# Finer-grained hand-offs between ScalarE, VectorE and TensorE in the stick-breaking and forgetting attention heads: per-bank softplus, suffix-sum matmuls and value weighing

A Trainium2 kernel in raw Bass, reviewed for correctness before it was run.

## The reference

~~~python
import jax, jax.numpy as jnp
from jax import lax
import numpy as np
D_MODEL = 1024
BATCH = 1
SEQ = 512
DEPTH = 1
HEAD_DIM = 64
N_HEADS_SB = 8
N_HEADS_FOX = 8
D_SB = N_HEADS_SB * HEAD_DIM
D_FOX = N_HEADS_FOX * HEAD_DIM
D_MIX = D_SB + D_FOX
D_IN = 3 * D_SB + 3 * D_FOX + N_HEADS_FOX
D_FF = 2816
D_PLE = 256
BLOCK_Q = 128
EPS = 1e-6
FFN_RES_WEIGHT = 0.5
FORGET_BIAS_INIT = 3.0
kernel_name = "hybrid_stickbreak_fox_macaron_block"
def rms_norm(x, g):
    xf = x.astype(jnp.float32)
    y = xf * lax.rsqrt(jnp.mean(xf * xf, axis=-1, keepdims=True) + EPS)
    return (y * g.astype(jnp.float32)).astype(x.dtype)
def swiglu(h, w_gate, w_up, w_down):
    return (jax.nn.silu(h @ w_gate) * (h @ w_up)) @ w_down
def split_heads(t, n_heads):
    b, s, _ = t.shape
    return t.reshape(b, s, n_heads, HEAD_DIM).transpose(0, 2, 1, 3)
def merge_heads(t):
    b, h, s, d = t.shape
    return t.transpose(0, 2, 1, 3).reshape(b, s, h * d)
def stick_breaking_block(q_blk, k_pre, v_pre, q_start):
    n_q = q_blk.shape[2]
    n_k = k_pre.shape[2]
    z = jnp.einsum('bhqd,bhkd->bhqk', q_blk.astype(jnp.float32), k_pre.astype(jnp.float32)) * (HEAD_DIM ** -0.5)
    t_idx = q_start + jnp.arange(n_q)[:, None]
    s_idx = jnp.arange(n_k)[None, :]
    causal = s_idx < t_idx
    log_1m_beta = jnp.where(causal, jax.nn.log_sigmoid(-z), 0.0)
    tail = lax.cumsum(log_1m_beta, axis=3, reverse=True) - log_1m_beta
    a = jnp.where(causal, jnp.exp(jax.nn.log_sigmoid(z) + tail), 0.0)
    return jnp.einsum('bhqk,bhkd->bhqd', a, v_pre.astype(jnp.float32))
def forgetting_block(q_blk, k_pre, v_pre, fcum_q, fcum_k, q_start):
    n_q = q_blk.shape[2]
    n_k = k_pre.shape[2]
    logits = jnp.einsum('bhqd,bhkd->bhqk', q_blk.astype(jnp.float32), k_pre.astype(jnp.float32)) * (HEAD_DIM ** -0.5)
    logits = logits + fcum_q[..., :, None] - fcum_k[..., None, :]
    t_idx = q_start + jnp.arange(n_q)[:, None]
    s_idx = jnp.arange(n_k)[None, :]
    logits = jnp.where(s_idx <= t_idx, logits, -jnp.inf)
    w = jax.nn.softmax(logits, axis=-1)
    return jnp.einsum('bhqk,bhkd->bhqd', w, v_pre.astype(jnp.float32))
def token_mixer(h, w_in, b_forget, sb_group_g, fox_group_g, w_out):
    b, s, _ = h.shape
    proj = h @ w_in
    o = np.cumsum([0, D_SB, D_SB, D_SB, D_FOX, D_FOX, D_FOX, N_HEADS_FOX])
    q_sb = split_heads(proj[..., o[0]:o[1]], N_HEADS_SB)
    k_sb = split_heads(proj[..., o[1]:o[2]], N_HEADS_SB)
    v_sb = split_heads(proj[..., o[2]:o[3]], N_HEADS_SB)
    q_fx = split_heads(proj[..., o[3]:o[4]], N_HEADS_FOX)
    k_fx = split_heads(proj[..., o[4]:o[5]], N_HEADS_FOX)
    v_fx = split_heads(proj[..., o[5]:o[6]], N_HEADS_FOX)
    f_logit = proj[..., o[6]:o[7]].astype(jnp.float32) + b_forget.astype(jnp.float32)
    fcum = lax.cumsum(jax.nn.log_sigmoid(f_logit), axis=1).transpose(0, 2, 1)
    outs_sb, outs_fx = [], []
    for i in range(s // BLOCK_Q):
        s0 = i * BLOCK_Q
        s1 = s0 + BLOCK_Q
        outs_sb.append(stick_breaking_block(q_sb[:, :, s0:s1], k_sb[:, :, :s1], v_sb[:, :, :s1], s0))
        outs_fx.append(forgetting_block(q_fx[:, :, s0:s1], k_fx[:, :, :s1], v_fx[:, :, :s1],
                                        fcum[:, :, s0:s1], fcum[:, :, :s1], s0))
    o_sb = merge_heads(jnp.concatenate(outs_sb, axis=2))
    o_fx = merge_heads(jnp.concatenate(outs_fx, axis=2))
    merged = jnp.concatenate([rms_norm(o_sb, sb_group_g), rms_norm(o_fx, fox_group_g)], axis=-1)
    return merged.astype(h.dtype) @ w_out
def setup_inputs(seed: int = 0) -> dict:
    key = jax.random.key(seed)
    ks = iter(jax.random.split(key, 32))
    def dense(shape, fan_in):
        return jax.random.normal(next(ks), (DEPTH,) + shape, jnp.float32) * (fan_in ** -0.5)
    def gain(dim):
        return 1.0 + 0.02 * jax.random.normal(next(ks), (DEPTH, dim), jnp.float32)
    inp = {}
    inp["x"] = jax.random.normal(next(ks), (BATCH, SEQ, D_MODEL), jnp.float32)
    inp["p"] = jax.random.normal(next(ks), (DEPTH, BATCH, SEQ, D_PLE), jnp.float32)
    inp["ffn1_pre_g"] = gain(D_MODEL)
    inp["ffn1_w_gate"] = dense((D_MODEL, D_FF), D_MODEL)
    inp["ffn1_w_up"] = dense((D_MODEL, D_FF), D_MODEL)
    inp["ffn1_w_down"] = dense((D_FF, D_MODEL), D_FF)
    inp["ffn1_post_g"] = gain(D_MODEL)
    inp["mix_pre_g"] = gain(D_MODEL)
    inp["w_in"] = dense((D_MODEL, D_IN), D_MODEL)
    inp["b_forget"] = FORGET_BIAS_INIT + 0.5 * jax.random.normal(next(ks), (DEPTH, N_HEADS_FOX), jnp.float32)
    inp["sb_group_g"] = gain(D_SB)
    inp["fox_group_g"] = gain(D_FOX)
    inp["w_out"] = dense((D_MIX, D_MODEL), D_MIX)
    inp["mix_post_g"] = gain(D_MODEL)
    inp["ffn2_pre_g"] = gain(D_MODEL)
    inp["ffn2_w_gate"] = dense((D_MODEL, D_FF), D_MODEL)
    inp["ffn2_w_up"] = dense((D_MODEL, D_FF), D_MODEL)
    inp["ffn2_w_down"] = dense((D_FF, D_MODEL), D_FF)
    inp["ffn2_post_g"] = gain(D_MODEL)
    inp["ple_pre_g"] = gain(D_MODEL)
    inp["w_ple_gate"] = dense((D_MODEL, D_MODEL), D_MODEL)
    inp["w_ple_proj"] = dense((D_PLE, D_MODEL), D_PLE)
    inp["ple_post_g"] = gain(D_MODEL)
    return inp
def reference(x, p, ffn1_pre_g, ffn1_w_gate, ffn1_w_up, ffn1_w_down, ffn1_post_g,
              mix_pre_g, w_in, b_forget, sb_group_g, fox_group_g, w_out, mix_post_g,
              ffn2_pre_g, ffn2_w_gate, ffn2_w_up, ffn2_w_down, ffn2_post_g,
              ple_pre_g, w_ple_gate, w_ple_proj, ple_post_g):
    for i in range(DEPTH):
        f1 = swiglu(rms_norm(x, ffn1_pre_g[i]), ffn1_w_gate[i], ffn1_w_up[i], ffn1_w_down[i])
        x = x + FFN_RES_WEIGHT * rms_norm(f1, ffn1_post_g[i])
        m = token_mixer(rms_norm(x, mix_pre_g[i]), w_in[i], b_forget[i],
                        sb_group_g[i], fox_group_g[i], w_out[i])
        x = x + rms_norm(m, mix_post_g[i])
        f2 = swiglu(rms_norm(x, ffn2_pre_g[i]), ffn2_w_gate[i], ffn2_w_up[i], ffn2_w_down[i])
        x = x + FFN_RES_WEIGHT * rms_norm(f2, ffn2_post_g[i])
        gate = jax.nn.sigmoid(rms_norm(x, ple_pre_g[i]) @ w_ple_gate[i])
        e = gate * (p[i] @ w_ple_proj[i])
        x = x + rms_norm(e, ple_post_g[i])
    return x
_drawn_inputs = setup_inputs
def setup_inputs(seed=0):
    import zlib
    import numpy as np
    out = dict(_drawn_inputs(seed))
    spreads = {}
    factors = {'ffn1_pre_g': 3.938,
     'ffn1_post_g': 5.565,
     'mix_pre_g': 3.333,
     'sb_group_g': 23.919,
     'fox_group_g': 24.442,
     'mix_post_g': 12.32,
     'ffn2_pre_g': 24.019,
     'ffn2_post_g': 37.685,
     'ple_pre_g': 33.9,
     'ple_post_g': 24.111}
    for name, (base, spread) in spreads.items():
        noise = np.random.default_rng([zlib.crc32(name.encode()), seed]).standard_normal(out[name].shape)
        drawn = base * np.exp(spread * noise) if base else spread * noise
        out[name] = __import__('jax').numpy.asarray(drawn.astype(out[name].dtype))
    for name, factor in factors.items():
        out[name] = (out[name] * factor).astype(out[name].dtype)
    return out
~~~

## The kernel before

This version passed the check below.

Parts that the change does not touch are left out, as marked.

~~~python
import concourse.bass as bass
from concourse import mybir
from contextlib import ExitStack
P = 128
SEQ = 512
D = 1024
DC = D // P
FF = 2816
FC = FF // P
HEADS = 8
HD = 64
TILES = HEADS // 2
D_PLE = 256
TB = SEQ // P
EPS = 1e-6
MASKED = -1e30
GAINS = [("ffn1_pre_g", 8), ("ffn1_post_g", 8), ("mix_pre_g", 8), ("sb_group_g", 4), ("fox_group_g", 4),
         ("mix_post_g", 8), ("ffn2_pre_g", 8), ("ffn2_post_g", 8), ("ple_pre_g", 8)]
GAIN_AT = {}
GAIN_ROWS = 0
for _name, _rows in GAINS:
    GAIN_AT[_name] = GAIN_ROWS
    GAIN_ROWS += _rows
SLOTS = 4
STEP_UNITS = 8
STEPS = FC // 2
PLAIN = 3
UP_UNITS = PLAIN * STEP_UNITS
FAST = STEPS - PLAIN
BLOCKS = 7
DOWN_UNITS = 2 * FC
TILE_UNITS = 12
PARTS = DC
PAIR_UNITS = 3
OUT_UNITS = PARTS + PAIR_UNITS * (DC // 2)
EARLY = 6
TAIL_STEPS = 2
BODY_STEPS = STEPS - TAIL_STEPS
TAIL_UNITS = 4 * TAIL_STEPS
PLE_UNITS = 20
U_UP = [0, UP_UNITS + DOWN_UNITS + TILES * TILE_UNITS + OUT_UNITS]
U_DOWN = [u + UP_UNITS for u in U_UP]
U_MIX = U_DOWN[0] + DOWN_UNITS
U_OUT = U_MIX + TILES * TILE_UNITS
U_PAIR = U_OUT + PARTS
PAIR_ORDER = [(0, 0), (1, 0), (0, 1), (0, 2), (1, 1), (1, 2), (2, 0), (2, 1), (2, 2), (3, 0), (3, 1), (3, 2)]
UNITS = U_DOWN[1] + DOWN_UNITS
K_G1, K_T1, K_T2, K_T3, K_G2, K_T4, K_U2 = range(BLOCKS)
SUM_T1, SUM_T3, SUM_T2, SUM_T4 = range(1, 5)
BLOCK_SUM = {K_T1: SUM_T1, K_T2: SUM_T2, K_T3: SUM_T3, K_T4: SUM_T4}
RAW_G1, RAW_U1, RAW_U2, RAW_G2 = range(4)
BLOCK_RAW = [RAW_G1, RAW_G1, RAW_G1, RAW_U1, RAW_G2, RAW_G1, RAW_U2]
BLOCK_BANK = [0, 1, 3, 2, 0, 2, 1]
RING = [0, 1, 2, 3, 4, 5, 1, 2, 0, 3, 4, 1, 2, 5]
RING_FREE = [18, 20, 22, 24, 22, 24]
X_SUM = [4, 9, 11, 10, 8, 8, 12]
X_PARTS = 8 + 4 + BLOCKS
# ... lines 58 to 62 left out
ALIAS_ROW = 28
HID_ROWS = [(36, 38), (18, 42)]
def ple_low_row(i):
    return i + (20 if i < 16 else 24)
MIX_PAIRS = [(3, 4), (2, 5), (0, 1)]
MIX_FIRST = [(2, 0), (2, 1), (2, 2), (3, 0), (3, 1), (3, 2), (0, 2), (0, 1), (1, 2), (0, 0), (1, 0), (1, 1)]
MIX_BANK = [0, 1, 7, 4, 6, 5]
Z_AT = {0: (0, 0, 512), 3: (1, 0, 128), 1: (1, 128, 384), 2: (2, 0, 256)}
Z_BANKS = [[0], [3, 1], [2]]
Z_W = [512, 512, 256]
Z_COLS = sum(Z_W)
PART_BANKS = [[(4,), (7, 4), (4,)], [(7,), (4, 0), (1,)]]
PART_AT = [[(0,), (1, 2), (3,)], [(4,), (5, 6), (7,)]]
PART_ROW = [2, 3, 4, 5, 6, 7, 0, 1]
EVICTED = PARTS - 2
T_PART = [2, 5]
BANK4_FREE = {2: 1, 3: 3, 5: 4}
L_AT = {3: (0, 0, 512), 2: (1, 0, 384), 0: (1, 384, 128), 1: (2, 0, 256)}
PROJ_BANK = [5, 6, 7, 4, 5]
E_AHEAD = [0, 1, 2]
E_AHEAD_BANK = [5, 6, 7]
E_REST = [3, 4, 5, 6, 7]
GATE_BANK = [5, 6, 7, 4] * 2
XT_BANK = [1, 2, 3, 0] * 2
LAST_COLS = [slice(0, 256), slice(256, 512)]
LAST_BANK = 5
HALVES = [slice(0, 256), slice(256, 512)]
X_PIECES = [(0, 1), (1, 2), (2, 4), (4, 6), (6, 8)]
X_PIECE = [i for i, (first, end) in enumerate(X_PIECES) for _ in range(first, end)]
N_FFN1_PRE, N_FFN1_POST, N_MIX_PRE, N_SB, N_FOX, N_MIX_POST, N_FFN2_PRE, N_FFN2_POST, N_PLE_PRE = range(9)
SQ_AT = [0, 8, 17, 25, 29, 33, 42, 50, 59, 67]
ADD_AT = [0, 7, 12, 19, 23, 27, 32, 39, 44, 51]
SUM_AT = [0, 1, 3, 4, 5, 6, 8, 9, 11, 12]
HALVED = [N_FFN1_POST, N_FFN2_POST]
ORDER = [range(8), [4, 5, 6, 7, 0, 1, 2, 3], range(8), range(8)]
FIRST_THREE = [(0, 0), (0, 1), (1, 0)]
SECOND_AHEAD = [(), (), (0,), (1, 2), (3,), (4,), (5, 6), (7,)]
# ... lines 100 to 105 left out
def build(nc, t, out):
    f32, f32r = mybir.dt.float32, mybir.dt.float32r
    ALU, ACT, AX = mybir.AluOpType, mybir.ActivationFunctionType, mybir.AxisListType.X
    MUL, ADD, SUB, MAX, MIN = ALU.mult, ALU.add, ALU.subtract, ALU.max, ALU.min
    def ds(start, size):
        return bass.ds(start, size)
    with ExitStack() as ctx:
        def sb(name, shape, dt=f32):
            return ctx.enter_context(nc.sbuf_tensor(name, shape, dt))
        def sem(name):
            return ctx.enter_context(nc.semaphore(name))
# ... lines 117 to 145 left out
        def pair(ap):
            return ap.rearrange("p r n -> p (r n)")
        def over_rows(first, count):
            return over[:, first - ALIAS_ROW:first - ALIAS_ROW + count, :]
        xc = [[big[:, 2 * BLOCKS * part + 2 * j:2 * BLOCKS * part + 2 * j + 2, :].rearrange("p r (c n) -> p (r c) n", n=2 * P)
# ... lines 151 to 154 left out
        TOK = [slice(0, 2 * P), slice(2 * P, SEQ)]
# ... lines 156 to 177 left out
        pt_r = [wide[:, 2 + i, :] for i in range(2)]
        def ple_row(part, i):
            if isinstance(i, int):
                row = ple_low_row(i) if part else i
# ... lines 182 to 190 left out
        e_dram = nc.dram_tensor("e_ahead", (len(E_AHEAD), P, SEQ), f32)
# ... lines 192 to 203 left out
        bank = [ctx.enter_context(nc.psum_tensor(f"bank{i}", [P, SEQ], f32)) for i in range(8)]
        Z, O_BANK, G_BANK, L_BANKS, T_BANK = bank[0:3], bank[3], bank[4], [bank[5], bank[6]], bank[7]
        LAST_Y = [bank[7], bank[2]]
        PT_BANKS = [L_BANKS[1], L_BANKS[0], T_BANK]
# ... lines 208 to 256 left out
        def _(sp):
# ... lines 258 to 376 left out
            def double_fx(tile):
# ... lines 378 to 380 left out
                for hh in range(2):
# ... lines 382 to 385 left out
                    sp.dma_start(plain(q_aug[hh][halves[hh], :]), plain(qf_both[hh][halves[hh], :])).then_inc(fx_doubled[hh], 16)
                    sp.dma_start(plain(q_aug[hh][first:first + 2, :]), plain(f4[hd:hd + 33:32, :])).then_inc(fx_doubled[hh], 16)
                    sp.dma_start(plain(k_aug[hh][first + 32:first + 34, :]),
                                 plain(f4[64 + hd:64 + hd + 33:32, :])).then_inc(fx_doubled[hh], 16)
# ... lines 390 to 421 left out
            for i, c in enumerate(LAST_COLS):
                sp.wait_ge(out_ready, 2 * TB + i)
                sp.dma_start(out[0, SEQ - P:SEQ, 512 + c.start:512 + c.stop], sig[3][:, c]).then_inc(out_stored[3], 16)
            for i in range(4):
# ... lines 426 to 472 left out
        CONSTS, IDENT = 10, 4
        def gate_bank(r, c):
            return bank[LAST_BANK if c.start else GATE_BANK[r]]
        def w_slot(p, slot, first, size=P):
            return w_r[:, p, slot, first:first + size]
        def v_source(kind):
            return (T_BANK, O_BANK)[kind][:, :].rearrange("p (s h d) -> p s h d", s=TB, h=2)
        @block.scalar
        def _(act):
# ... lines 482 to 503 left out
            def factor(n, slot, s_bank, count, half=0, c=slice(0, SEQ)):
                act.wait_ge(summed, SUM_AT[n] + half + 1)
                act.activation(rms[:, slot, c], s_bank[:, c], ACT.Ln, bias=eps_col[:, :], scale=1.0 / count).then_inc(ln_done, 1)
                act.wait_ge(ln_done, SUM_AT[n] + half + 1)
                act.activation(rms[:, slot, c], rms[:, slot, c], ACT.Exp, scale=-0.5).then_inc(rms_ready, 1)
            def factor_halves(n, banks):
                for h, c in enumerate(HALVES):
                    factor(n, 0, banks[h], D, h, c)
            def prep(stage, n, gain, used, between=None):
# ... lines 513 to 515 left out
                for i, k in enumerate(ORDER[stage]):
                    for h, c in enumerate(HALVES if i == 0 else (slice(0, SEQ),)):
                        act.wait_ge(x_ready, updated(stage, 0) - 1 + h if i == 0 else updated(stage, i))
                        act.activation(xg[:, 0, k, c], xT[:, k, c], ACT.Copy, scale=gains[:, g + k:g + k + 1]).then_inc(xg_hi, 1)
                    squares(n, i, xT[:, k, :])
                    if between:
# ... lines 522 to 691 left out
            def qk_split(tile, kind):
                first = isinstance(tile, int) and tile == 0
                act.wait_ge(hold_ready, (2, 4)[kind] if first else 6 * tile + 3 * kind)
                q, k, cq = ((q_both, k_twice, 0), (qf_both, kf_twice, 3))[kind]
                for hh in range(2):
                    act.activation(q[hh][halves[hh], :], hold[halves[hh], cq, :], ACT.Copy).then_inc(qk_hi, 1)
                    act.activation(k[hh][halves[hh], :], hold[halves[hh], cq + 1, :], ACT.Copy).then_inc(qk_hi, 1)
            def v_split(tile, kind):
                act.wait_ge(v_t, 2 * tile + kind + 1)
                act.activation(v_r[kind][:, :, :, 0, :], v_source(kind), ACT.Copy).then_inc(v_hi, 1)
            def softplus(hd):
                for b in range(3):
                    e = el[:, 512 * b:512 * b + Z_W[b]]
                    act.wait_ge(z_done, 3 * hd + b + 1)
                    act.activation(e, Z[b][:, 0:Z_W[b]], ACT.Abs).then_inc(absz, 1)
                    act.wait_ge(absz, 3 * hd + b + 1)
                    act.activation(e, e, ACT.Exp, scale=-1.0).then_inc(exp_z, 1)
                    act.wait_ge(exp_z, 3 * hd + b + 1)
                    act.activation(e, e, ACT.Ln, bias=1.0).then_inc(lnz, 1)
                for b in range(3):
                    c = slice(512 * b, 512 * b + Z_W[b])
                    act.wait_ge(sp_full, 3 * hd + b + 1)
                    act.activation(sp_r[0][:, c], spf[:, c], ACT.Copy).then_inc(sp_hi, 1)
            def mixer_start():
                for j in range(EARLY, 9):
                    ahead(U_MIX, 0, TILE_UNITS, j)
                    if j == 7:
                        factor(N_MIX_PRE, 0, bank[2], D)
                    if j == EARLY:
                        act.wait_ge(wf_zero, 1)
                        act.wait_ge(wf_loaded, 16)
                        act.activation(wf_part[0], wf_raw, ACT.Copy).then_inc(wf_hi, 1)
                act.sem_inc(a_exp, 1)
                qk_split(0, 0)
                act.wait_ge(f4_ready, 1)
                act.wait_ge(b_loaded, 16)
                act.activation(fa, fz, ACT.Abs, bias=b_col[:, :]).then_inc(f_act, 1)
                act.wait_ge(f_act, 1)
                act.activation(fa, fa, ACT.Exp, scale=-1.0).then_inc(f_act, 1)
                act.wait_ge(f_act, 2)
                act.activation(fa, fa, ACT.Ln, bias=1.0).then_inc(f_act, 1)
                ahead(U_MIX, 0, TILE_UNITS, 9)
                qk_split(0, 1)
# ... lines 735 to 737 left out
                act.wait_ge(f_act, 4)
                act.activation(f4[64:64 + HEADS, :], plain(f4[0:HEADS, :]), ACT.Copy, scale=-1.0).then_inc(f_act, 1)
                act.wait_ge(f_step, 5)
                act.activation(f4[96:96 + HEADS, :], plain(f4[32:32 + HEADS, :]), ACT.Copy, scale=-1.0).then_inc(f_act, 1)
                softplus(0)
                ahead(U_MIX, 0, TILE_UNITS, 10)
                ahead(U_MIX, 0, TILE_UNITS, 11)
            def mixer_tile(j, more):
                for hh in range(2):
# ... lines 747 to 759 left out
                    def softmax_exp(i, b):
# ... lines 761 to 763 left out
                        act.wait_ge(neg_max, 4 * hd + (1, 3, 3, 4)[i])
                        act.activation(pr[:, first:first + w], src, ACT.Exp, bias=stat[:, 0, b:b + 1],
                                       accum_out=stat[:, 1, b:b + 1]).then_inc(p_exp, 1)
                    if hh == 0:
                        v_split(j, 0)
                        v_split(j, 1)
                        if not more:
                            unit(0)
                    for i, b in enumerate((3, 2, 0)):
                        softmax_exp(i, b)
                    if hh == 1 and more:
                        unit(0)
                        unit(1)
                    act.wait_ge(tri_done, hd + 1)
                    for b in range(3):
                        c = slice(512 * b, 512 * b + Z_W[b])
                        act.activation(el[:, c], Z[b][:, 0:Z_W[b]], ACT.Exp).then_inc(a_exp, 1)
                        act.wait_ge(a_exp, 3 * hd + b + 2)
                        act.activation(sp_r[0][:, c], el[:, c], ACT.Copy).then_inc(a_hi, 1)
                    softmax_exp(3, 1)
                    if hh == 0 and more:
                        unit(0)
                        unit(1)
                    if hh == 1 and not more:
                        unit(0)
                    unit(2)
                    unit(3)
                    if hh == 1 and more:
                        qk_split(j + 1, 0)
                    def out_copy(kind):
                        act.wait_ge(o_done, 2 * hd + kind + 2)
                        act.activation(o_sum[halves[hh], kind, :], O_BANK[halves[0], :], ACT.Copy).then_inc(o_half, 1)
                    def out_hi(kind, gain):
                        if hh == 0:
# ... lines 798 to 800 left out
                        act.activation(oT[0][:, ds(j + 4 * kind, 1), :], o_sum[:, kind, :].unsqueeze(1), ACT.Copy,
                                       scale=g).then_inc(o_hi, 1)
                        act.wait_ge(added, ADD_AT[N_SB] + 2 * j + kind)
                        act.activation(o_sq, o_sum[:, kind, :], ACT.Square).then_inc(squared, 1)
# ... lines 805 to 842 left out
            def first_hi(k):
                g = GAIN_AT["ffn1_pre_g"]
                act.wait_ge(x_loaded[X_PIECE[k]], 16)
                if k == 0:
                    act.wait_ge(gains_loaded, 16)
                act.activation(xg[:, 0, k, :], xT[:, k, :], ACT.Copy, scale=gains[:, g + k:g + k + 1]).then_inc(xg_hi, 1)
            def first_square(k):
                squares(N_FFN1_PRE, k, xT[:, k, :])
# ... lines 851 to 908 left out
            act.wait_ge(summed, SUM_AT[N_PLE_PRE] + 1)
            act.activation(cols[:, 0, :], bank[0][:, 0:TB], ACT.Ln, bias=eps_col[:, :], scale=1.0 / D).then_inc(pre_ln, 1)
            act.wait_ge(pre_ln, 1)
            act.activation(cols[:, 0, :], cols[:, 0, :], ACT.Exp, scale=-0.5).then_inc(pre_ready, 1)
            act.wait_ge(pre_ready, 1)
            act.preload_act_table_set("sigmoid_and_others")
# ... lines 915 to 917 left out
            for b in range(TB):
                last = b == TB - 1
                def sigmoid(r, c=slice(0, SEQ), done=0):
# ... lines 921 to 923 left out
                    act.activation(sig[r % 4][:, c], gate_bank(r, c)[:, c], ACT.Sigmoid,
                                   scale=cols[:, 0, b:b + 1]).then_inc(sig_done, 1)
                def square(r):
                    half = r % 2
# ... lines 928 to 943 left out
                act.wait_ge(post_sum, b + 1)
                act.activation(cols[:, 3, b:b + 1], cols[:, 3, b:b + 1], ACT.Ln, bias=eps_col[:, :], scale=1.0 / D).then_inc(post_ln, 1)
                act.wait_ge(post_ln, b + 1)
                act.activation(cols[:, 3, b:b + 1], cols[:, 3, b:b + 1], ACT.Exp, scale=-0.5).then_inc(post_ready, 1)
        @block.vector
        def _(dve):
            def lo_of(at, slot):
                dve.wait_ge(w_hi, at)
                dve.tensor_tensor(w_slot(1, slot, 0, 4 * P), w_raw[:, slot, :], plain(w_slot(0, slot, 0, 4 * P)),
                                  SUB).then_inc(w_lo, 1)
            def ahead(base, i, stride, j):
                if isinstance(i, int) and base + stride * i + j + SLOTS >= UNITS:
# ... lines 956 to 979 left out
            def low(stage, i, gain):
                g = GAIN_AT[gain]
                k = ORDER[stage][i]
                for h, c in enumerate(HALVES if i == 0 else (slice(0, SEQ),)):
                    dve.wait_ge(xg_hi, 9 * stage + h if i == 0 else x_at(stage, i))
                    dve.scalar_tensor_tensor(xg[:, 1, k, c], xT[:, k, c], gains[:, g + k:g + k + 1],
                                             plain(xg[:, 0, k, c]), MUL, SUB).then_inc(xg_lo, 1)
            def into_x(stage, n, gain, source, pre_gain, between=None):
                g = GAIN_AT[gain]
# ... lines 989 to 1017 left out
            def block_split_lo(f, q, k):
                n = BLOCKS * q + k
                place = RING[n % len(RING)]
                dve.wait_ge(block_hi, BLOCKS * FAST * f + n + 1)
                dve.tensor_tensor(ring[1][place], raw_set[q % 2][BLOCK_RAW[k]], plain(ring[0][place]), SUB).then_inc(block_lo, 1)
            def add_block(f, q, into, other, loaded):
                raw = raw_set[q % 2]
# ... lines 1025 to 1038 left out
            def x_part(f, i):
# ... lines 1040 to 1044 left out
                elif i == DC:
                    dve.wait_ge(x_sum, at + DC)
                    if f == 1:
                        dve.wait_ge(ahead_stored, 16 * len(E_AHEAD))
                    dve.tensor_tensor(xs[K_T1], xn[:, 4:8, TOK[1]], xn[:, 0:4, TOK[1]], SUB).then_inc(x_sum, 1)
                elif i == DC + 1:
                    dve.tensor_tensor(xs[K_T3], xn[:, 0:4, TOK[0]], xn[:, 0:4, TOK[1]], SUB).then_inc(x_sum, 1)
                elif i == DC + 2:
                    dve.wait_ge(x_sum, at + DC + 1)
                    dve.tensor_tensor(xs[K_T2], xs[K_T1], xn[:, 0:4, TOK[0]], ADD).then_inc(x_sum, 1)
                elif i == DC + 3:
                    dve.wait_ge(x_sum, at + DC + 3)
                    dve.tensor_tensor(xs[K_U2], xs[K_T2], xn[:, 4:8, TOK[0]], SUB).then_inc(x_sum, 1)
                else:
                    j = i - DC - 4
                    dve.wait_ge(xc_hi, BLOCKS * f + j + 1)
                    dve.tensor_tensor(xc[1][j], x_src[j], plain(xc[0][j]), SUB).then_inc(xc_lo, 1)
            def hid_split_lo(f, s, slot):
                dve.wait_ge(hid_hi, STEPS * f + 1 + s)
                dve.tensor_tensor(hid[slot][1], hidden_f[:, ds(2 * s, 2), :], plain(hid[slot][0]), SUB).then_inc(hid_lo, 1)
            def up(f):
                n = N_FFN1_PRE if f == 0 else N_FFN2_PRE
# ... lines 1067 to 1148 left out
                for q in range(FAST):
# ... lines 1150 to 1166 left out
                    dve.wait_ge(g1_copied, at + 1)
                    dve.tensor_tensor(u, sil[q % 2][:, 0, :], banks[3][:, :], SUB).then_inc(u_done, 1)
                    if not last:
                        block_split_lo(f, q + 1, K_G1)
# ... lines 1171 to 1193 left out
            def ple_lo_row(i, slot):
                dve.wait_ge(ple_hi, i + 1)
                dve.tensor_tensor(ple_row(1, i), ple_raw[slot].unsqueeze(1), plain(ple_row(0, i)), SUB).then_inc(ple_lo, 1)
            def down(f):
                n = N_FFN1_POST if f == 0 else N_FFN2_POST
# ... lines 1199 to 1213 left out
                if f == 1:
                    for i in range(2):
                        ple_lo_row(2 * BODY_STEPS - 2 + i, i)
                    for c in range(2):
                        dve.wait_ge(p_hi, c + 1)
                        dve.tensor_tensor(pT_r[1][:, c, :], pT[:, c, :], plain(pT_r[0][:, c, :]), SUB).then_inc(p_lo, 1)
                for j in range(4):
                    ahead(base, 0, 4, j)
                if f == 0:
                    for i in range(2):
                        dve.wait_ge(ahead_hi, i + 1)
                        dve.tensor_tensor(pp_w[1][:, i, :], ple_raw[i], plain(pp_w[0][:, i, :]), SUB).then_inc(ahead_lo, 1)
                    for i, b in enumerate(E_AHEAD):
                        dve.wait_ge(ahead_hi, i + 3)
                        dve.tensor_tensor(pp_p[i][:, 1, :, :], pT[:, :, P * b:P * b + P], plain(pp_p[i][:, 0, :, :]),
                                          SUB).then_inc(ahead_lo, 1)
                for m in range(4):
                    add(n, m)
# ... lines 1232 to 1243 left out
            def hold_tile_column(c, src, held=hold_ready):
                scale = HD ** -0.5 if c in (0, 3) else 1.0
                dve.scalar_tensor_tensor(hold[:, c, :], src, scale, rms[:, 0, :], MUL, MUL).then_inc(held, 1)
            def qk_split(tile, kind):
                q, k, low, cq = ((q_both, k_twice, k_low, 0), (qf_both, kf_twice, k_aug, 3))[kind]
                for hh in range(2):
                    dve.wait_ge(qk_hi, 8 * tile + (4 * kind + 2 * hh + 1))
                    dve.tensor_tensor(q[hh][others[hh], :], hold[halves[hh], cq, :], plain(q[hh][halves[hh], :]),
                                      SUB).then_inc(qk_lo, 1)
                    dve.wait_ge(qk_hi, 8 * tile + (4 * kind + 2 * hh + 2))
                    dve.tensor_tensor(low[hh][halves[hh], :], hold[halves[hh], cq + 1, :], plain(k[hh][halves[hh], :]),
                                      SUB).then_inc(qk_lo, 1)
            def v_split(tile, kind):
                dve.wait_ge(v_hi, 2 * tile + kind + 1)
                dve.tensor_tensor(v_r[kind][:, :, :, 1, :], v_source(kind), plain(v_r[kind][:, :, :, 0, :]),
                                  SUB).then_inc(v_lo, 1)
            def softplus(hd, b):
                c = slice(512 * b, 512 * b + Z_W[b])
                dve.wait_ge(lnz, 3 * hd + b + 1)
                dve.scalar_tensor_tensor(spf[:, c], Z[b][:, 0:Z_W[b]], 0.0, el[:, c], MAX, ADD).then_inc(sp_full, 1)
            def softplus_lo(hd):
                for b in range(3):
                    c = slice(512 * b, 512 * b + Z_W[b])
                    dve.wait_ge(sp_hi, 3 * hd + b + 1)
                    dve.tensor_tensor(sp_r[1][:, c], spf[:, c], plain(sp_r[0][:, c]), SUB).then_inc(sp_lo, 1)
            def mixer_start():
                for j in range(EARLY, 9):
                    ahead(U_MIX, 0, TILE_UNITS, j)
                    if j == EARLY:
                        dve.wait_ge(wf_hi, 1)
                        dve.tensor_tensor(wf_part[1], wf_raw, plain(wf_part[0]), SUB).then_inc(wf_lo, 1)
                dve.memset(scan_ones, 1.0).then_inc(f_step, 1)
                dve.wait_ge(rms_ready, SUM_AT[N_MIX_PRE] + 1)
                dve.memset(acc[:, 0, :], 0.0).then_inc(acc_zero, 1)
# ... lines 1278 to 1295 left out
                dve.wait_ge(f_step, 2)
                dve.tensor_tensor(fz, fz, fa, SUB).then_inc(f_step, 1)
                dve.wait_ge(f_step, 3)
                dve.tensor_tensor_scan(fl, scan_ones, fz, 0.0, MUL, ADD).then_inc(f_step, 1)
                ahead(U_MIX, 0, TILE_UNITS, 9)
                dve.wait_ge(f_act, 4)
                dve.wait_ge(f_step, 4)
                dve.tensor_tensor(f4[32:32 + HEADS, :], fl, plain(f4[0:HEADS, :]), SUB).then_inc(f_step, 1)
                qk_split(0, 1)
                hold_pair(1)
                for b in range(3):
                    softplus(0, b)
                softplus_lo(0)
                ahead(U_MIX, 0, TILE_UNITS, 10)
                ahead(U_MIX, 0, TILE_UNITS, 11)
            def mixer_tile(j, more):
                for hh in range(2):
                    hd = 2 * j + hh
                    def part_out(x):
                        for r, b in zip(PART_AT[hh][x // 2], PART_BANKS[hh][x // 2]):
                            row = PART_ROW[r]
                            if r < EVICTED:
                                dve.wait_ge(part_hi, r + 1)
                                dve.tensor_tensor(xg[:, 1, row, :], bank[b][:, :], plain(xg[:, 0, row, :]), SUB).then_inc(part_lo, 1)
                            if (hh, x) != (1, 2):
                                ahead(U_OUT, 0, 0, r)
                    def unit(x):
                        if more:
                            ahead(U_MIX + TILE_UNITS, j, TILE_UNITS, 6 * hh + x)
                        elif x % 2 == 0:
                            part_out(x)
                    def project_out(g):
                        if more:
                            dve.wait_ge(w_used, U_MIX + TILE_UNITS + 6 * hh + 2 * g + 2 + TILE_UNITS * j)
                            hold_tile_column(3 * hh + g, G_BANK[:, :])
                    def softmax_max(b):
                        lb, at, w = L_AT[b]
                        dve.reduce_max(stat[:, 0, b:b + 1], L_BANKS[lb % 2][:, at:at + w], AX, negate=True).then_inc(neg_max, 1)
                    project_out(0)
                    dve.wait_ge(l_done, 3 * hd + 1)
                    softmax_max(3)
                    dve.wait_ge(l_done, 3 * hd + 2)
                    softmax_max(2)
                    softmax_max(0)
                    def normalise(i, b):
                        lb, at, w = L_AT[b]
                        c = slice(512 * lb + at, 512 * lb + at + w)
                        dve.wait_ge(p_exp, 4 * hd + i + 1)
                        dve.reciprocal(stat[:, 2, b:b + 1], stat[:, 1, b:b + 1]).then_inc(rcp, 1)
                        dve.wait_ge(rcp, 4 * hd + i + 1)
                        dve.tensor_scalar(pr[:, c], pr[:, c], stat[:, 2, b:b + 1], None, MUL).then_inc(p_scaled, 1)
# ... lines 1347 to 1358 left out
                    for b in range(3):
                        c = slice(512 * b, 512 * b + Z_W[b])
                        dve.wait_ge(a_hi, 3 * hd + b + 1)
                        dve.tensor_tensor(sp_r[1][:, c], el[:, c], plain(sp_r[0][:, c]), SUB).then_inc(a_lo, 1)
                    normalise(3, 1)
                    if hh == 0 and more:
# ... lines 1365 to 1377 left out
                    def out_lo(kind, gain):
# ... lines 1379 to 1381 left out
                        dve.scalar_tensor_tensor(oT[1][:, ds(j + 4 * kind, 1), :].squeeze(1), o_sum[:, kind, :],
                                                 gains[:, ds(GAIN_AT[gain] + j, 1)],
                                                 plain(oT[0][:, ds(j + 4 * kind, 1), :].squeeze(1)), MUL, SUB).then_inc(o_out, 1)
                        add_out(j, kind)
                    out_sum(0)
                    for b in range(3):
                        c = slice(512 * b, 512 * b + Z_W[b])
                        dve.wait_ge(pt_hi, 3 * hd + b + 1)
                        dve.tensor_tensor(pt_r[1][:, c], PT_BANKS[b][:, 0:Z_W[b]],
                                          plain(pt_r[0][:, c]), SUB).then_inc(pt_lo, 1)
                    if hh == 0:
                        softplus(hd + 1, 0)
                        softplus(hd + 1, 1)
                        project_out(2)
                        softplus(hd + 1, 2)
                        softplus_lo(hd + 1)
                        unit(4)
                        unit(5)
                        out_sum(1)
                    else:
                        if more:
                            qk_split(j + 1, 1)
                            unit(4)
                        project_out(2)
                        out_lo(0, "sb_group_g")
                        if not more:
                            for r in PART_AT[1][1] + PART_AT[1][2]:
                                ahead(U_OUT, 0, 0, r)
                        unit(5)
                        out_sum(1)
                        if more:
                            for b in range(3):
                                softplus(hd + 1, b)
                            softplus_lo(hd + 1)
                        out_lo(1, "fox_group_g")
            def first_lo(k):
                g = GAIN_AT["ffn1_pre_g"]
                dve.wait_ge(xg_hi, k + 1)
                dve.scalar_tensor_tensor(xg[:, 1, k, :], xT[:, k, :], gains[:, g + k:g + k + 1],
                                         plain(xg[:, 0, k, :]), MUL, SUB).then_inc(xg_lo, 1)
            dve.wait_ge(gains_loaded, 16)
            lo_of(1, 0)
            first_lo(0)
# ... lines 1425 to 1547 left out
        def _(pe):
# ... lines 1549 to 1573 left out
            def sum_rows(n, s_bank, slot=0):
                pe.wait_ge(added, ADD_AT[n + 1])
                pe.matmul(s_bank[:, :], ones[:, :], acc[:, slot, :], start=True, stop=True).then_inc(summed, 1)
            def sum_halves(n, banks):
                pe.wait_ge(added, ADD_AT[n + 1])
# ... lines 1579 to 1584 left out
                for h, c in enumerate(HALVES):
# ... lines 1586 to 1591 left out
                    pe.matmul(banks[h][:, c], ones[:, :], rest[:, 1, c], start=False, stop=True,
                              skip_group_check=True).then_inc(summed, 1)
            def up(f, stage):
                n = N_FFN1_PRE if f == 0 else N_FFN2_PRE
# ... lines 1596 to 1682 left out
            def down(f):
                n = N_FFN1_POST if f == 0 else N_FFN2_POST
                def unit(u, slot, chunk, half, start=False, stop=False, static=0):
                    pe.wait_ge(w_lo, u + 1)
                    step, c = chunk
# ... lines 1688 to 1782 left out
            def first_scores(tile, hh):
# ... lines 1784 to 1786 left out
                for b in range(3):
# ... lines 1788 to 1794 left out
                    pe.matmul(Z[b][:, 0:masked], ident_r, mask_sb[:, 0:masked], start=False, stop=True,
                              skip_group_check=True).then_inc(z_done, 1)
            def v_transpose(kind):
                c, b = ((2, T_BANK), (5, O_BANK))[kind]
# ... lines 1799 to 1801 left out
            def mixer_tile(j, more):
                for hh in range(2):
# ... lines 1804 to 1857 left out
                    project(0)
                    parts(0)
                    if more:
                        first_logits()
                    if hh == 0:
                        pe.wait_ge(hold_ready, 6 * j + 4)
                        pe.wait_ge(o_added, 2 * hd + 1)
                        v_transpose(0)
                        v_transpose(1)
                    pe.wait_ge(sp_lo, 3 * hd + 3)
                    for c in range(TB):
                        b, at, w = Z_AT[c]
                        for jc in range(c, TB):
                            jb, jat, jw = Z_AT[jc]
                            off = at + (jc - c) * P
                            lhs = tri_r if jc == c else full_r
                            for part in range(2):
                                last = pe.matmul(Z[b][:, off:off + jw], lhs, sp_r[part][:, 512 * jb + jat:512 * jb + jat + jw],
                                                 start=False, stop=(jc == TB - 1 and part == 1), skip_group_check=True)
                    last.then_inc(tri_done, 1)
                    pe.wait_ge(p_exp, 4 * hd + 1)
                    logits(1).then_inc(l_done, 1)
                    project(1)
                    parts(1)
                    def weigh(kind, a):
                        for c in range(TB):
                            b, at, w = Z_AT[c]
                            first = 512 * b + at
                            v = v_cols[kind][:, (2 * c + hh) * P:(2 * c + hh + 1) * P]
                            for part in range(2):
                                last = pe.matmul(O_BANK[:, c * P:SEQ], v, a[part][:, first:first + w], start=c == 0 and part == 0,
                                                 stop=c == TB - 1 and part == 1, skip_group_check=True)
                        last.then_inc(o_done, 1)
                    pe.wait_ge(a_lo, 3 * hd + 3)
                    pe.wait_ge(o_added, 2 * hd + 1)
                    if hh == 0:
                        pe.wait_ge(v_lo, 2 * j + 2)
                    weigh(0, sp_r)
                    pe.wait_ge(p_scaled, 4 * hd + 4)
                    for b in range(3):
                        tbank = PT_BANKS[b]
                        if tbank is T_BANK and not more:
                            pe.wait_ge(part_lo, T_PART[hh])
                        for c in Z_BANKS[b]:
                            _, at, w = Z_AT[c]
                            for q in range(c, TB):
                                lb, lat, _ = L_AT[q]
                                first = 512 * lb + lat + c * P
                                last = pe.transpose(tbank[:, at + (q - c) * P:at + (q - c + 1) * P],
                                                    pr[:, first:first + P], ident[:, :])
                        last.then_inc(pt_done, 1)
                    if hh == 0:
                        first_scores(j, 1)
                    project(2)
                    parts(2)
                    pe.wait_ge(pt_lo, 3 * hd + 3)
                    pe.wait_ge(o_added, 2 * hd + 2)
                    weigh(1, pt_r)
                    if hh == 1 and more:
                        first_scores(j + 1, 0)
            pe.wait_ge(consts, 1)
            keep_busy(14, bank[0])
            pe.wait_ge(consts, IDENT)
            up(0, 0)
            down(0)
            pe.wait_ge(pad_zero, 10)
            mixer_start()
# ... lines 1925 to 1945 left out
            def second_halves(i):
# ... lines 1947 to 1970 left out
                for q in range(2):
# ... lines 1972 to 1980 left out
                    if i == 0 and q == 0:
                        pe.wait_ge(added, ADD_AT[N_FOX + 1])
                        pe.matmul(bank[6][:, :], ones[:, :], acc[:, 0, :], start=True, stop=True).then_inc(summed, 1)
                        pe.matmul(bank[7][:, :], ones[:, :], acc[:, 1, :], start=True, stop=True).then_inc(summed, 1)
            first_halves(0)
            first_halves(1)
# ... lines 1987 to 2038 left out
NAMES = ["ffn1_w_gate", "ffn1_w_up", "ffn1_w_down", "w_in", "b_forget", "w_out", "ffn2_w_gate", "ffn2_w_up", "ffn2_w_down",
         "w_ple_gate", "w_ple_proj", "ple_post_g"]
def kernel(**inputs):
# ... lines 2042 to 2050 left out
    for name, array in laid_out.items():
        arrays[f"in_{name}"] = np.ascontiguousarray(array)
        tensors[name] = nc.dram_tensor(f"in_{name}", arrays[f"in_{name}"].shape, mybir.dt.float32, kind="ExternalInput").ap()
    out = nc.dram_tensor("out_x", (1, SEQ, D), mybir.dt.float32, kind="ExternalOutput").ap()
# ... lines 2055 to 2058 left out
~~~

## The change

The change shortens the chain of dependent steps in each attention head by handing work over one score bank at a time. ScalarE interleaves the magnitude, exponential, logarithm and rounding steps of the three banks, and VectorE interleaves its softplus and low-part steps to match. TensorE starts the suffix-sum matmuls as soon as one bank's high part is ready, then its low part, and signals each finished bank through `tri_done`. The weighing matmuls likewise wait bank by bank on `a_lo` and `pt_lo`, and the first softmax maximum moves ahead of the projection copy.

~~~diff
--- before.py
+++ after.py
@@ -699,20 +699,34 @@
             def v_split(tile, kind):
                 act.wait_ge(v_t, 2 * tile + kind + 1)
                 act.activation(v_r[kind][:, :, :, 0, :], v_source(kind), ACT.Copy).then_inc(v_hi, 1)
             def softplus(hd):
-                for b in range(3):
-                    e = el[:, 512 * b:512 * b + Z_W[b]]
+                e = [el[:, 512 * b:512 * b + Z_W[b]] for b in range(3)]
+                def magnitude(b):
                     act.wait_ge(z_done, 3 * hd + b + 1)
-                    act.activation(e, Z[b][:, 0:Z_W[b]], ACT.Abs).then_inc(absz, 1)
+                    act.activation(e[b], Z[b][:, 0:Z_W[b]], ACT.Abs).then_inc(absz, 1)
+                def exponential(b):
                     act.wait_ge(absz, 3 * hd + b + 1)
-                    act.activation(e, e, ACT.Exp, scale=-1.0).then_inc(exp_z, 1)
+                    act.activation(e[b], e[b], ACT.Exp, scale=-1.0).then_inc(exp_z, 1)
+                def logarithm(b):
                     act.wait_ge(exp_z, 3 * hd + b + 1)
-                    act.activation(e, e, ACT.Ln, bias=1.0).then_inc(lnz, 1)
-                for b in range(3):
+                    act.activation(e[b], e[b], ACT.Ln, bias=1.0).then_inc(lnz, 1)
+                def high(b):
                     c = slice(512 * b, 512 * b + Z_W[b])
                     act.wait_ge(sp_full, 3 * hd + b + 1)
                     act.activation(sp_r[0][:, c], spf[:, c], ACT.Copy).then_inc(sp_hi, 1)
+                magnitude(0)
+                magnitude(1)
+                exponential(0)
+                magnitude(2)
+                logarithm(0)
+                exponential(1)
+                exponential(2)
+                logarithm(1)
+                high(0)
+                logarithm(2)
+                high(1)
+                high(2)
             def mixer_start():
                 for j in range(EARLY, 9):
                     ahead(U_MIX, 0, TILE_UNITS, j)
                     if j == 7:
@@ -773,14 +787,22 @@
                         softmax_exp(i, b)
                     if hh == 1 and more:
                         unit(0)
                         unit(1)
-                    act.wait_ge(tri_done, hd + 1)
-                    for b in range(3):
+                    def weights(b):
                         c = slice(512 * b, 512 * b + Z_W[b])
+                        act.wait_ge(tri_done, 3 * hd + b + 1)
                         act.activation(el[:, c], Z[b][:, 0:Z_W[b]], ACT.Exp).then_inc(a_exp, 1)
+                    def weights_hi(b):
+                        c = slice(512 * b, 512 * b + Z_W[b])
                         act.wait_ge(a_exp, 3 * hd + b + 2)
                         act.activation(sp_r[0][:, c], el[:, c], ACT.Copy).then_inc(a_hi, 1)
+                    weights(0)
+                    weights(1)
+                    weights_hi(0)
+                    weights(2)
+                    weights_hi(1)
+                    weights_hi(2)
                     softmax_exp(3, 1)
                     if hh == 0 and more:
                         unit(0)
                         unit(1)
@@ -1260,13 +1282,19 @@
             def softplus(hd, b):
                 c = slice(512 * b, 512 * b + Z_W[b])
                 dve.wait_ge(lnz, 3 * hd + b + 1)
                 dve.scalar_tensor_tensor(spf[:, c], Z[b][:, 0:Z_W[b]], 0.0, el[:, c], MAX, ADD).then_inc(sp_full, 1)
-            def softplus_lo(hd):
-                for b in range(3):
-                    c = slice(512 * b, 512 * b + Z_W[b])
-                    dve.wait_ge(sp_hi, 3 * hd + b + 1)
-                    dve.tensor_tensor(sp_r[1][:, c], spf[:, c], plain(sp_r[0][:, c]), SUB).then_inc(sp_lo, 1)
+            def softplus_lo(hd, b):
+                c = slice(512 * b, 512 * b + Z_W[b])
+                dve.wait_ge(sp_hi, 3 * hd + b + 1)
+                dve.tensor_tensor(sp_r[1][:, c], spf[:, c], plain(sp_r[0][:, c]), SUB).then_inc(sp_lo, 1)
+            def softplus_all(hd):
+                softplus(hd, 0)
+                softplus(hd, 1)
+                softplus_lo(hd, 0)
+                softplus(hd, 2)
+                softplus_lo(hd, 1)
+                softplus_lo(hd, 2)
             def mixer_start():
                 for j in range(EARLY, 9):
                     ahead(U_MIX, 0, TILE_UNITS, j)
                     if j == EARLY:
@@ -1302,11 +1330,9 @@
                 dve.wait_ge(f_step, 4)
                 dve.tensor_tensor(f4[32:32 + HEADS, :], fl, plain(f4[0:HEADS, :]), SUB).then_inc(f_step, 1)
                 qk_split(0, 1)
                 hold_pair(1)
-                for b in range(3):
-                    softplus(0, b)
-                softplus_lo(0)
+                softplus_all(0)
                 ahead(U_MIX, 0, TILE_UNITS, 10)
                 ahead(U_MIX, 0, TILE_UNITS, 11)
             def mixer_tile(j, more):
                 for hh in range(2):
@@ -1330,11 +1356,11 @@
                             hold_tile_column(3 * hh + g, G_BANK[:, :])
                     def softmax_max(b):
                         lb, at, w = L_AT[b]
                         dve.reduce_max(stat[:, 0, b:b + 1], L_BANKS[lb % 2][:, at:at + w], AX, negate=True).then_inc(neg_max, 1)
-                    project_out(0)
                     dve.wait_ge(l_done, 3 * hd + 1)
                     softmax_max(3)
+                    project_out(0)
                     dve.wait_ge(l_done, 3 * hd + 2)
                     softmax_max(2)
                     softmax_max(0)
                     def normalise(i, b):
@@ -1391,11 +1417,13 @@
                                           plain(pt_r[0][:, c]), SUB).then_inc(pt_lo, 1)
                     if hh == 0:
                         softplus(hd + 1, 0)
                         softplus(hd + 1, 1)
+                        softplus_lo(hd + 1, 0)
                         project_out(2)
                         softplus(hd + 1, 2)
-                        softplus_lo(hd + 1)
+                        softplus_lo(hd + 1, 1)
+                        softplus_lo(hd + 1, 2)
                         unit(4)
                         unit(5)
                         out_sum(1)
                     else:
@@ -1409,11 +1437,9 @@
                                 ahead(U_OUT, 0, 0, r)
                         unit(5)
                         out_sum(1)
                         if more:
-                            for b in range(3):
-                                softplus(hd + 1, b)
-                            softplus_lo(hd + 1)
+                            softplus_all(hd + 1)
                         out_lo(1, "fox_group_g")
             def first_lo(k):
                 g = GAIN_AT["ffn1_pre_g"]
                 dve.wait_ge(xg_hi, k + 1)
@@ -1863,37 +1889,42 @@
                         pe.wait_ge(hold_ready, 6 * j + 4)
                         pe.wait_ge(o_added, 2 * hd + 1)
                         v_transpose(0)
                         v_transpose(1)
-                    pe.wait_ge(sp_lo, 3 * hd + 3)
-                    for c in range(TB):
-                        b, at, w = Z_AT[c]
-                        for jc in range(c, TB):
-                            jb, jat, jw = Z_AT[jc]
-                            off = at + (jc - c) * P
-                            lhs = tri_r if jc == c else full_r
-                            for part in range(2):
-                                last = pe.matmul(Z[b][:, off:off + jw], lhs, sp_r[part][:, 512 * jb + jat:512 * jb + jat + jw],
-                                                 start=False, stop=(jc == TB - 1 and part == 1), skip_group_check=True)
-                    last.then_inc(tri_done, 1)
+                    for jb in range(3):
+                        for part in range(2):
+                            pe.wait_ge((sp_hi, sp_lo)[part], 3 * hd + jb + 1)
+                            for jc in Z_BANKS[jb]:
+                                _, jat, jw = Z_AT[jc]
+                                for c in range(jc + 1):
+                                    b, at, w = Z_AT[c]
+                                    off = at + (jc - c) * P
+                                    ends = (jb, part) == (2, 1)
+                                    last = pe.matmul(Z[b][:, off:off + jw], tri_r if jc == c else full_r,
+                                                     sp_r[part][:, 512 * jb + jat:512 * jb + jat + jw],
+                                                     start=False, stop=ends, skip_group_check=True)
+                                    if ends:
+                                        last.then_inc(tri_done, 1)
                     pe.wait_ge(p_exp, 4 * hd + 1)
                     logits(1).then_inc(l_done, 1)
                     project(1)
                     parts(1)
-                    def weigh(kind, a):
-                        for c in range(TB):
-                            b, at, w = Z_AT[c]
-                            first = 512 * b + at
-                            v = v_cols[kind][:, (2 * c + hh) * P:(2 * c + hh + 1) * P]
-                            for part in range(2):
-                                last = pe.matmul(O_BANK[:, c * P:SEQ], v, a[part][:, first:first + w], start=c == 0 and part == 0,
-                                                 stop=c == TB - 1 and part == 1, skip_group_check=True)
+                    def weigh(kind, a, a_ready):
+                        for b in range(3):
+                            pe.wait_ge(a_ready, 3 * hd + b + 1)
+                            for c in Z_BANKS[b]:
+                                _, at, w = Z_AT[c]
+                                first = 512 * b + at
+                                v = v_cols[kind][:, (2 * c + hh) * P:(2 * c + hh + 1) * P]
+                                for part in range(2):
+                                    last = pe.matmul(O_BANK[:, c * P:SEQ], v, a[part][:, first:first + w],
+                                                     start=c == 0 and part == 0, stop=b == 2 and part == 1,
+                                                     skip_group_check=True)
                         last.then_inc(o_done, 1)
-                    pe.wait_ge(a_lo, 3 * hd + 3)
                     pe.wait_ge(o_added, 2 * hd + 1)
                     if hh == 0:
                         pe.wait_ge(v_lo, 2 * j + 2)
-                    weigh(0, sp_r)
+                    weigh(0, sp_r, a_lo)
                     pe.wait_ge(p_scaled, 4 * hd + 4)
                     for b in range(3):
                         tbank = PT_BANKS[b]
                         if tbank is T_BANK and not more:
@@ -1909,11 +1940,10 @@
                     if hh == 0:
                         first_scores(j, 1)
                     project(2)
                     parts(2)
-                    pe.wait_ge(pt_lo, 3 * hd + 3)
                     pe.wait_ge(o_added, 2 * hd + 2)
-                    weigh(1, pt_r)
+                    weigh(1, pt_r, pt_lo)
                     if hh == 1 and more:
                         first_scores(j + 1, 0)
             pe.wait_ge(consts, 1)
             keep_busy(14, bank[0])
~~~

## The check

The check is the build for the chip, then a run in the instruction-level simulator with its race detector on. The run must end, and the outputs must be finite and agree with the reference within bounds. The ways it can end:

A. it passes
B. a data race: two accesses to the same memory (SBUF, PSUM or DRAM) that nothing orders, a PSUM bank conflict among them
C. a semaphore race: a wait that different increments can meet, or an increment or clear that is not ordered with a wait and can change what the wait sees
D. deadlock or hang: instructions wait on each other for ever, whether the build finds the cycle, the simulator stops, or the run times out
E. NaN or inf turns up in an output or on the way
F. wrong values: finite, but they differ from the reference by more than the check allows
G. a read of memory that was never written or still holds another tile's data, or an access out of bounds
H. the build refuses the kernel: no space, an operand or instruction that the hardware rules do not allow, or a check of the builder such as low-precision accumulation
I. the chip stops the program with an error

## The review, before the run

**Counts**
- `tri_done` now rises three times per head. The increments come at `(jb, part) == (2, 1)`, where `jc` is 2 and `c` runs 0, 1, 2, so banks 0, 1, 2 are signalled in that order. All `jc = 3` and `jc = 1` terms were issued at `jb = 1`, so each bank is complete when signalled. ScalarE waits `3 * hd + b + 1`, which matches.
- `absz`, `exp_z`, `lnz`, `sp_full`, `sp_hi`, `sp_lo`, `a_exp`, `a_hi` and `a_lo` still rise once per bank in bank order, each from one engine.

**Deadlock**
- ScalarE's `high(0)` waits for VectorE's `softplus(0)`, which needs only `logarithm(0)`. VectorE's `softplus_lo(0)` needs `high(0)`, and `softplus(2)` needs `logarithm(2)`, which follows `high(0)`. There is no cycle.
- `project_out(0)` after `softmax_max(3)` is safe as far as shown. TensorE issues `project(0)` and then `first_logits()`, and nothing visible between them needs the copy.

**Buffers found safe**
- `weights_hi(0)` overwrites `sp_r[0][:, 0:512]` while the last two suffix matmuls may run. Those read `sp_r[1][:, 1024:1280]`, so nothing overlaps. `weights_hi(2)` and the low part of bank 2 come after the third `tri_done`.
- `el` is rewritten by `weights` only after TensorE has seen `sp_lo` at `3 * hd + 3`, so every softplus read is over.
- `weigh` visits chunks 0, 3, 1, 2. Chunk 0 comes first with `start` and covers all 512 columns, so later chunks accumulate correctly. `a_lo` implies `a_hi`, and `pt_lo` follows the high part. `O_BANK` is still guarded by `o_added`.
- Changed `stop` flags do not alter data. The group check is skipped, and the Trainium skill's page on PSUM says the last-matmul flag has no observable effect.

**Least trusted place: suffix matmuls into the Z banks**

These matmuls accumulate in place into the scores that softplus reads. VectorE's `softplus(hd, b)` reads `Z[b][:, 0:Z_W[b]]` for the `MAX` term. Before the change, TensorE waited for `sp_lo` at `3 * hd + 3`, so all three reads were over.

Now take `jb = 1, part = 0`. The wait is `sp_hi >= 3 * hd + 2`. `Z_BANKS[1]` is `[3, 1]`, so `jc = 3` comes first and `c` runs 0 to 3. At `c = 2`, `Z_AT[2]` is `(2, 0, 256)`, `off` is `0 + (3 - 2) * 128 = 128`, and `jw` is 128. The matmul writes `Z[2][:, 128:256]`.

What TensorE knows by then:
- `sp_hi` 2 comes from `high(1)`, which waited for `sp_full` 2. That proves `softplus(0)` and `softplus(1)`, and by ScalarE's order `magnitude(2)`.
- `sp_lo` 1, waited at `jb = 0`, comes from `softplus_lo(0)`. VectorE runs that before `softplus(2)`.

Nothing covers `softplus(2)`, which reads `Z[2][:, 0:256]`. `logarithm(2)` releases it, and `high(1)` follows that logarithm on ScalarE, so the two run side by side. The first wait to cover it is `sp_lo >= 3 * hd + 2` at `part = 1`, one step too late.

In the `hh == 0` VectorE path, `project_out(2)` also stands between `softplus_lo(hd + 1, 0)` and `softplus(hd + 1, 2)`. The visible waits ahead of the suffix loop, `hold_ready` and `o_added`, rest on work before `softplus(2)`.

The other writes of that step are covered. Banks 0 and 1 were read by `softplus(0)` and `softplus(1)`.

So a TensorE write and a VectorE read of the same PSUM bytes are unordered, in every head. The same page says such a meeting in one bank and quadrant is a collision error, not a stall. If the write won, the softplus of chunk 2 for the last 128 queries would use altered scores. A detector that follows semaphore order reports the pair whatever the timing.

**Numerics**: only the order of summation changes.

Chances: A 9%, B 80%, C 3%, D 3%, E 0.5%, F 3%, G 0.5%, H 0.5%, I 0.5%.
Forecast: B

## The result

The version failed with a data race.

~~~text
PsumBankConflict: PSUM bank conflict (core 0): PE WRITE(bank2) and the earlier DVE READ(bank2) both use PSUM bank 2, partitions 0-31, and nothing orders them: the earlier instruction is DVE instruction #362 and engine PE is only synchronized with DVE instructions through #361. Two engines may not access one 2048-byte PSUM bank within the same 32-partition quadrant at the same time, reads included and whether or not their bytes overlap (here partitions 0-127 on DVE and 0-127 on PE): the bank is one single-ported RAM per partition and the hardware does not arbitrate. On trn2 the NEFF runs to completion and NRT reports TRAINIUM_NC_ERROR_TYPE_PSUM_COLLISION (NRT_EXEC_COMPLETED_WITH_ERR, code 1004), a colliding read can return corrupted data and a colliding Activation or DVE write is mostly dropped; measured for every pairing of a PE write, an Activation read or write and a DVE read or write in one block, clean across quadrants and across banks. Order the two with a semaphore wait, or put them on different banks. (neuron-cc's scheduler fences such pairs, in a pass concourse does not run; Tile serializes the accesses to each PSUM bank.)
Prior Instruction I-3485 : DVE TensorScalarPtr wait:S[lnz]>=3 out=[dt.float32@scratch_set+5376:[[11264, 128], [1, 256]]] in=[dt.float32@bank2_set:[[512, 128], [1, 256]], 0, dt.float32@scratch_set+4096:[[11264, 128], [1, 256]]] op0=AluOpType.max reverse0=False op1=AluOpType.add reverse1=False apply_transpose=False is_tensor_scalar_addr=False is_scalar_tensor_tensor=True is_tensor_tensor_scan=False negate_second_output=False  update:S[sp_full]++1
Current Instruction I-7399 :  PE Matmult out=[dt.float32@bank2_set+128:[[512, 128], [1, 128]]] in=[dt.float32r@big_set+17920:[[22528, 128], [1, 128]], dt.float32r@const_r_set+256:[[896, 128], [1, 128]]] start_tensor_calc=False stop_tensor_calc=False tile_size=(128, 128) tile_position=(0, 0) 
~~~

## The repair

A later version passed the same check. Against the failing version:

~~~diff
--- before.py
+++ after.py
@@ -1893,21 +1893,25 @@
                     for jb in range(3):
                         for part in range(2):
                             pe.wait_ge((sp_hi, sp_lo)[part], 3 * hd + jb + 1)
                             for jc in Z_BANKS[jb]:
                                 _, jat, jw = Z_AT[jc]
                                 for c in range(jc + 1):
                                     b, at, w = Z_AT[c]
                                     off = at + (jc - c) * P
                                     ends = (jb, part) == (2, 1)
-                                    last = pe.matmul(Z[b][:, off:off + jw], tri_r if jc == c else full_r,
-                                                     sp_r[part][:, 512 * jb + jat:512 * jb + jat + jw],
-                                                     start=False, stop=ends, skip_group_check=True)
+                                    parts_now = (part,)
+                                    if b > jb:
+                                        parts_now = (0, 1) if part else ()
+                                    for x in parts_now:
+                                        last = pe.matmul(Z[b][:, off:off + jw], tri_r if jc == c else full_r,
+                                                         sp_r[x][:, 512 * jb + jat:512 * jb + jat + jw],
+                                                         start=False, stop=ends, skip_group_check=True)
                                     if ends:
                                         last.then_inc(tri_done, 1)
                     pe.wait_ge(p_exp, 4 * hd + 1)
                     logits(1).then_inc(l_done, 1)
                     project(1)
                     parts(1)
                     def weigh(kind, a, a_ready):
                         for b in range(3):
                             pe.wait_ge(a_ready, 3 * hd + b + 1)
~~~

## Why

**The pair in the message.** The DVE side waits `S[lnz]>=3` and reads `bank2_set:[[512, 128], [1, 256]]` with `op0=AluOpType.max`. That is VectorE's `softplus(hd, b)` with `3 * hd + b + 1 = 3` and a 256-column bank, so `hd = 0` and `b = 2`.

The PE side writes `bank2_set+128`, 128 columns wide. In the suffix loop only `jc = 3`, `c = 2` gives that. `Z_AT[2]` is `(2, 0, 256)`, so `off = 0 + (3 - 2) * 128 = 128`. `Z_AT[3]` is `(1, 0, 128)`, so `jw = 128`. Chunk 3 lives in bank 1, so this matmul is issued at `jb = 1`.

**The missing order.** The failing version waits `pe.wait_ge((sp_hi, sp_lo)[part], 3 * hd + jb + 1)`. At `jb = 1`, `part = 0`, TensorE has seen `sp_hi` 2 and, from the trip before, `sp_lo` 1.
- `sp_hi` 2 comes from `high(1)`, which waited for `sp_full` 2. That covers `softplus(0)` and `softplus(1)` on VectorE.
- `sp_lo` 1 comes from `softplus_lo(0, 0)`. In `softplus_all` the next VectorE call is `softplus(hd, 2)`.

The message says PE is synchronised with DVE through #361 and that the read is #362. That fits #361 being `softplus_lo(0, 0)` and #362 being `softplus(0, 2)`.

The wait proves that the matmul's input exists. It does not prove that the bank it accumulates into is finished with. The earlier version had `pe.wait_ge(sp_lo, 3 * hd + 3)` before the first suffix matmul, which covered every softplus read of all three banks.

**The repair.** The lines that remove the fault are `if b > jb:` and `parts_now = (0, 1) if part else ()`.
- `b > jb` holds for one matmul position only. At `jb = 0` there is only bank 0. At `jb = 1` only `jc = 3`, `c = 2` reaches bank 2. At `jb = 2` no bank is higher.
- That position issues nothing at `part = 0`. At `part = 1` it issues both parts, after `sp_lo >= 3 * hd + 2`.
- `sp_lo` 2 comes from `softplus_lo(hd, 1)`, which stands after `softplus(hd, 2)` in `softplus_all` and in the `hh == 0` path. The read is therefore over.

This is a cure and not a silenced check. The write moves behind a wait that the read precedes, and both parts are still added once. The wait also implies `sp_hi` 2, so `sp_r[0]` is ready. `tri_done` counts stay the same, because `ends` is true only at `(2, 1)`, where `parts_now` is `(part,)`.

The loop over `x` with `sp_r[x]` only carries this out. The repair leaves the new `tri_done` waits, the waits in `weigh`, the order on ScalarE and the moved `project_out(0)` as they were, and that version passed. None of them was at fault.

**Not settled.** The reported pair is from head 0. The same suffix-loop waits stand in every head, so later heads should show the same pair unless a wait in the left-out lines orders it, but no run shows it. The evidence also does not show whether the two accesses overlapped in time, or how much speed the deferral gives back.

## On a chip

It can do harm: the Trainium skill's page on PSUM says a TensorE write and a VectorE read in one bank and quadrant at the same time raise `PSUM_COLLISION` and can return wrong data to the reader. If the write lands first, the code itself shows that the softplus would read scores already altered by the suffix sum. Whether the two really meet on a chip depends on timing that nothing shown measures.

## The review in hindsight

The forecast was right, and it named the same pair the tool reported. The deciding step was to separate what a wait proves about the input from what it proves about the output bank: "At `c = 2`, `Z_AT[2]` is `(2, 0, 256)`, `off` is `0 + (3 - 2) * 128 = 128`". It then listed what TensorE knows from `sp_hi` 2 and `sp_lo` 1 and found that "Nothing covers `softplus(2)`". It also found the wait that would cover it, "`sp_lo >= 3 * hd + 2` at `part = 1`", which is the wait the repair relies on.

One small slip did not matter. The review says the "last two suffix matmuls may run" during `weights_hi(0)`. That step follows `weights(1)`, which waits for `tri_done` at `3 * hd + 2`, so at most one remains. It reads `sp_r[1]` at columns 1024 to 1280, and the conclusion of no overlap holds.

## What to carry to other kernels

When one wait for everything is split into a wait per piece, list for each instruction both what it reads and what it overwrites, and check that the new wait covers the other engines' reads and writes of its destination, which in PSUM means the whole bank within the 32-partition quadrants it touches and not only the bytes written. In-place accumulation is the risky form: work on piece `jb` may write into a bank `b > jb` that another engine has not finished reading. Work out the bank and column of every loop trip with numbers, and ask which instruction of the reading engine the wait has reached; here it stopped one instruction short.
